# A change to a kernel

A Trainium2 kernel in Tile for eight cores. Each change is traced through the code before it is run; then its result is given, and at the end why.

## The inputs

From the reference program:

~~~python
D_MODEL = 1024
BATCH = 1
SEQ = 256
DEPTH = 2
N_META = 16
HEAD_DIM = 64
N_Q_HEADS = 8
N_KV_HEADS = 2
GROUP = N_Q_HEADS // N_KV_HEADS
ATTN_WIDTH = N_Q_HEADS * HEAD_DIM
KV_WIDTH = N_KV_HEADS * HEAD_DIM
WINDOW = 128
BLOCK = 128
CONV_CH = D_MODEL // 2
CONV_WIDTH = 31
N_BUCKETS = 32
MAX_DISTANCE = 128
D_FF = 2816
N_EXPERTS = 8
TOP_K = 2
D_EXPERT = 1408
N_DENSE = (DEPTH + 1) // 2
N_MOE = DEPTH // 2
ALPHA = (2 * DEPTH) ** 0.25
BETA = (8 * DEPTH) ** -0.25
LN_EPS = 1e-5
Q_END = ATTN_WIDTH
K_END = Q_END + KV_WIDTH
V_END = K_END + KV_WIDTH
GLU_END = V_END + 2 * CONV_CH
GA_END = GLU_END + D_MODEL
GC_END = GA_END + D_MODEL
IN_WIDTH = GC_END
kernel_name = "hybrid_swa_conformer_moe_deepnorm"
_drawn_inputs = setup_float32
def setup_float32(seed: int = 0) -> dict:
    key = jax.random.key(0)
    ks = iter(jax.random.split(key, 32))
    n = lambda shape, s: jax.random.normal(next(ks), shape, jnp.float32) * s
    D = D_MODEL
    return {
        "x": n((BATCH, SEQ, D), 1.0),
        "meta_tokens": n((N_META, D), 1.0),
        "emb_ln_g": 1.0 + n((D,), 0.02),
        "emb_ln_b": n((D,), 0.02),
        "rel_bias": n((N_BUCKETS, N_Q_HEADS), 0.5),
        "w_in": n((DEPTH, D, IN_WIDTH), D ** -0.5),
        "conv_dw": n((DEPTH, CONV_WIDTH, CONV_CH), CONV_WIDTH ** -0.5),
        "conv_b": n((DEPTH, CONV_CH), 0.02),
        "conv_ln_g": 1.0 + n((DEPTH, CONV_CH), 0.02),
        "conv_ln_b": n((DEPTH, CONV_CH), 0.02),
        "sinks": n((DEPTH, N_Q_HEADS), 0.5),
        "w_attn_proj": n((DEPTH, ATTN_WIDTH, D), ATTN_WIDTH ** -0.5),
        "w_conv_proj": n((DEPTH, CONV_CH, D), CONV_CH ** -0.5),
        "w_out": n((DEPTH, D, D), BETA * D ** -0.5),
        "ln1_g": 1.0 + n((DEPTH, D), 0.02),
        "ln1_b": n((DEPTH, D), 0.02),
        "ffn_w_gate": n((N_DENSE, D, D_FF), D ** -0.5),
        "ffn_w_up": n((N_DENSE, D, D_FF), D ** -0.5),
        "ffn_w_down": n((N_DENSE, D_FF, D), BETA * D_FF ** -0.5),
        "router": n((N_MOE, D, N_EXPERTS), D ** -0.5),
        "moe_w_gate": n((N_MOE, N_EXPERTS, D, D_EXPERT), D ** -0.5),
        "moe_w_up": n((N_MOE, N_EXPERTS, D, D_EXPERT), D ** -0.5),
        "moe_w_down": n((N_MOE, N_EXPERTS, D_EXPERT, D), BETA * D_EXPERT ** -0.5),
        "ln2_g": 1.0 + n((DEPTH, D), 0.02),
        "ln2_b": n((DEPTH, D), 0.02),
    }
def setup_float32(seed=0):
    import zlib
    import numpy as np
    out = dict(_drawn_inputs(seed))
    spreads = {}
    factors = {'conv_b': 4.655, 'conv_ln_g': 14.124, 'conv_ln_b': 14.635, 'sinks': 8.0, 'rel_bias': 2.727}
    for name, (base, spread) in spreads.items():
        noise = np.random.default_rng([zlib.crc32(name.encode()), seed]).standard_normal(out[name].shape)
        drawn = base * np.exp(spread * noise) if base else spread * noise
        out[name] = __import__('jax').numpy.asarray(drawn.astype(out[name].dtype))
    for name, factor in factors.items():
        out[name] = (out[name] * factor).astype(out[name].dtype)
    return out
def setup_inputs():
    return {k: jnp.asarray(v).astype(jnp.bfloat16) for k, v in setup_float32(0).items()}
~~~

## The kernel

This version passes the check below. Parts that the changes do not touch are left out, as marked.

~~~python
import math
import ml_dtypes
import numpy as np
import concourse.bass as bass
from concourse import mybir
BF = mybir.dt.bfloat16
F32 = mybir.dt.float32
I32 = mybir.dt.int32
AF = mybir.ActivationFunctionType
OP = mybir.AluOpType
AX = mybir.AxisListType
G8 = [list(range(8))]
ALPHA = float((2 * 2) ** 0.25)
EPS = 1e-5
MASK = -30000.0
ALL = ("core_a", "core_b", "hbm")
def input_shard_spec():
    return {
        "rel_bias": (None, ALL),
        "conv_dw": (None, None, ALL),
        "conv_b": (None, ALL),
        "conv_ln_g": (None, ALL),
# ... lines 23 to 34 left out
def _bucket(d):
    n = np.maximum(d, 0)
    nf = np.maximum(n, 1).astype(np.float32)
    large = 16 + (np.log(nf / np.float32(16)) / np.float32(np.log(128 / 16)) * 16).astype(np.int32)
    return np.where(n < 16, n, np.minimum(large, 31))
# ... lines 40 to 53 left out
def kernel(tc, ins, outs):
    nc = tc.nc
    from contextlib import ExitStack
    with ExitStack() as es:
        cp = es.enter_context(tc.tile_pool(name="const", bufs=1))
        wp = es.enter_context(tc.tile_pool(name="wts", bufs=1))
        sp = es.enter_context(tc.tile_pool(name="work", bufs=1))
        gp = es.enter_context(tc.tile_pool(name="gath", bufs=1))
        pp = es.enter_context(tc.tile_pool(name="ps", bufs=4, space=bass.MemoryType.PSUM))
        dp = es.enter_context(tc.tile_pool(name="dram", bufs=1, space=bass.MemoryType.DRAM))
        _Kernel(nc, tc, ins, outs, cp, wp, sp, gp, pp, dp).run()
class _Kernel:
    def __init__(self, nc, tc, ins, outs, cp, wp, sp, gp, pp, dp):
        self.nc, self.tc, self.ins, self.outs = nc, tc, ins, outs
        self.cp, self.wp, self.sp, self.gp, self.pp, self.dp = cp, wp, sp, gp, pp, dp
        self.ncoll = 0
    def mm_ps(self, g):
        return self.pp.tile([128, 512], F32, tag=f"mm{g}", bufs=2, name="mm")
    def st_ps(self, g):
        return self.pp.tile([128, 512], F32, tag=f"st{g}", bufs=1, name="st")
    def tp_ps(self, g, n):
        return self.pp.tile([128, n], BF, tag=f"tp{g}", bufs=1, name="tp")
    def wk(self, g, shape, dt, name, tag=None):
        return self.sp.tile(shape, dt, name=name, tag=(tag or name) + str(g))
    def rsqrt(self, out, x, a, e, p=slice(0, 128)):
        nc = self.nc
        nc.scalar.activation(out, x.bitcast(I32), AF.Exp, scale=self.seed_scale, bias=self.seedb[p])
        nc.vector.tensor_tensor(a, out, out, OP.mult)
        nc.vector.tensor_tensor(e, a, x, OP.mult)
        nc.vector.tensor_scalar(a, e, 0.375, -1.25, OP.mult, OP.add)
        nc.vector.tensor_tensor(a, a, e, OP.mult)
        nc.vector.scalar_tensor_tensor(out, a, 1.875, out, OP.add, OP.mult)
    def sig2(self, out, t, x):
        self.nc.vector.scalar_tensor_tensor(out, t, 1.0, x, OP.add, OP.mult)
    def coll(self, src, dst, inc_kw, feed=0):
# ... lines 89 to 97 left out
        while self.lazy and feed > 0:
# ... lines 99 to 101 left out
            tc.add_manual_dep(
# ... lines 103 to 106 left out
    def allgather(self, src, dims, dt, name, tag, feed):
        e = self.gp.tile([128, 8] + dims, dt, name=name, tag=tag)
        self.coll(src, e[:].rearrange("p r a b -> p r (a b)") if len(dims) == 2 else e[:],
                  dict(repeat="R p f -> S p R f"), feed)
        return e
    def interleave(self, gens):
        free = {}
        live = [[t, i, gen, None] for i, (t, gen) in enumerate(gens)]
        while live:
            ready = [e for e in live if e[3] is None or e[3] in self.flags]
            e = min(ready, key=lambda e: (max(e[0], self.flags.get(e[3], 0.0)), e[1]))
            now = max(e[0], self.flags.get(e[3], 0.0))
            e[3] = None
            self.now = now
            try:
                spec = next(e[2])
            except StopIteration:
                live.remove(e)
                continue
            for eng, cost in spec:
                if eng == "W":
                    e[3] = cost
                elif eng == "F":
                    self.flags[cost] = now
                elif eng == "L":
                    now += cost
                else:
                    now = max(now, free.get(eng, 0.0)) + cost
                    free[eng] = now
                    now += 0.15
            e[0] = now
    def load_consts(self):
        nc, ins, cp, sp = self.nc, self.ins, self.cp, self.sp
        bf = ml_dtypes.bfloat16
        eye = np.eye(128, dtype=np.float32)
        i64 = np.concatenate([np.eye(64), np.eye(64)], 0).astype(np.float32)
        packed = np.concatenate([eye[::-1], i64], 1).astype(bf)
        idc = nc.inline_tensor(eye.astype(bf), name="id_const")
        pk = nc.inline_tensor(np.ascontiguousarray(packed), name="pk_const")
        oh = nc.inline_tensor(np.ascontiguousarray(_onehot().astype(bf)), name="oh_const")
        xa = sp.tile([128, 1024], BF, name="xa", tag="gt0")
        xm = sp.tile([16, 1024], BF, name="xm", tag="part0")
        xb = sp.tile([128, 1024], BF, name="xb", tag="gt1")
        self.xs = [xa, xm, xb]
        idt = cp.tile([128, 128], BF, name="idt")
        nc.sync.dma_start(out=xa[:], in_=ins["x"][0, 0:128])
        nc.scalar.dma_start(out=xm[:], in_=ins["meta_tokens"][:, :])
        nc.scalar.dma_start(out=idt[:], in_=idc[:, :])
        rb = cp.tile([33, 1], BF, name="rb")
        nc.vector.memset(rb[:], MASK)
        ohs = sp.tile([33, 800], BF, name="ohs", tag="mact1")
        nc.scalar.dma_start(out=rb[0:32, :], in_=ins["rel_bias"][:, :])
        nc.scalar.dma_start(out=ohs[:], in_=oh[:, :])
        ve = cp.tile([16, 128], BF, name="ve")
        nc.scalar.dma_start(out=ve[0:8, :], in_=ins["emb_ln_g"].rearrange("(k p) -> k p", p=128))
        nc.scalar.dma_start(out=ve[8:16, :], in_=ins["emb_ln_b"].rearrange("(k p) -> k p", p=128))
        nc.scalar.preload_act_table_set("exp_and_others")
        self.ident = idt[:]
        self.ve = ve
        nc.sync.dma_start(out=xb[:], in_=ins["x"][0, 128:256])
        small = nc.gpsimd.dma_start
        self.seed_scale = -0.5 * math.log(2.0) / 2**23
        self.seedb = cp.tile([128, 1], F32, name="seedb")
        nc.vector.memset(self.seedb[:], 0.5 * math.log(2.0) * (127 - 0.043))
        self.ones = cp.tile([128, 128], BF, name="ones")
        nc.vector.memset(self.ones[:], 1.0)
        self.avg = cp.tile([128, 128], BF, name="avg")
        nc.vector.memset(self.avg[:], 1.0 / 1024)
        self.cavg = cp.tile([128, 1], BF, name="cavg")
        nc.vector.memset(self.cavg[:], 1.0 / 512)
        self.pk = cp.tile([128, 192], BF, name="pk")
        small(out=self.pk[:], in_=pk[:, :])
        self.rev = self.pk[:, 0:128]
        self.i64 = self.pk[:, 128:192]
        dws = []
        for l in range(2):
            d = cp.tile([16, 128], BF, name=f"dwr{l}")
            nc.gpsimd.memset(d[:], 0.0)
            dws.append(d)
        def dwload(l):
            small(out=dws[l][0:15, :], in_=ins["conv_dw"][l, 0:30].rearrange("(a b) c -> a (b c)", b=2))
            small(out=dws[l][15:16, 0:64], in_=ins["conv_dw"][l, 30:31])
        dwload(0)
        self.vt = cp.tile([96, 128], BF, name="vt")
        nc.gpsimd.memset(self.vt[:], 0.0)
        self.snk = cp.tile([1, 2], BF, name="snk")
        def vecload():
            small(out=self.snk[:], in_=ins["sinks"].rearrange("a b -> b a"))
            row = 64
            for nm in ("conv_b", "conv_ln_g", "conv_ln_b"):
                small(out=self.vt[row:row + 2, 64:128], in_=ins[nm][:, :])
                row += 2
            row = 0
            for nm in ("ln1_g", "ln1_b", "ln2_g", "ln2_b"):
                small(out=self.vt[row:row + 16, :], in_=ins[nm].rearrange("l (k p) -> (l k) p", p=128))
                row += 16
            dwload(1)
        self.vecload = vecload
        self.consts2 = (dws, ohs, rb)
    def bias_consts(self):
        nc, cp, sp = self.nc, self.cp, self.sp
        dws, ohs, rb = self.consts2
        gv = cp.tile([1, 800], BF, name="gv")
        for o, n in ((0, 512), (512, 288)):
            ps = self.st_ps(1)
            nc.tensor.matmul(ps[0:1, 0:n], lhsT=rb[:], rhs=ohs[:, o:o + n], start=True, stop=True)
            nc.scalar.copy(gv[:, o:o + n], ps[0:1, 0:n])
        gd = self.dp.tile([1, 800], BF, name="gd")
        nc.scalar.dma_start(out=gd[:], in_=gv[:])
        self.hank = cp.tile([128, 288], BF, name="hank")
        for so, n, st, do in ((0, 128, 256, 0), (512, 16, 144, 256)):
            base = gd[0:1, so:so + n]
            src = bass.AP(tensor=base.tensor, offset=base.offset, ap=[[1, 128], [st, 2], [1, n]])
            nc.gpsimd.dma_start(out=self.hank[:, do:do + 2 * n].rearrange("p (a b) -> p a b", a=2), in_=src)
        self.vecload()
    def bias_mats(self):
        nc, cp = self.nc, self.cp
        ps = self.st_ps(1)
        nc.tensor.matmul(ps[:, 0:288], lhsT=self.rev, rhs=self.hank[:], start=True, stop=True)
        self.bm = [cp.tile([128, 144], BF, name="bm0"), cp.tile([128, 272], BF, name="bm1")]
        nc.scalar.copy(self.bm[0][:, 0:16], ps[:, 256:272])
        nc.scalar.copy(self.bm[0][:, 16:144], ps[:, 0:128])
        nc.scalar.copy(self.bm[1][:, 0:16], ps[:, 272:288])
        nc.scalar.copy(self.bm[1][:, 16:144], ps[:, 128:256])
        nc.scalar.copy(self.bm[1][:, 144:272], ps[:, 0:128])
    def vec_consts(self):
        nc, cp = self.nc, self.cp
        ps = self.tp_ps(1, 96)
        nc.tensor.transpose(ps[:, 0:96], self.vt[:], self.ident[0:96, 0:96])
        self.vec = cp.tile([128, 96], F32, name="vec")
        nc.vector.tensor_copy(self.vec[:], ps[:, 0:96])
        self.cvh = cp.tile([128, 4], F32, name="cvh")
        nc.vector.tensor_scalar(self.cvh[:], self.vec[:, 66:70], 0.5, None, OP.mult)
        self.avec = cp.tile([128, 64], F32, name="avec")
        nc.vector.tensor_scalar(self.avec[:], self.vec[:, 0:64], ALPHA, None, OP.mult)
    def conv_consts(self, l):
        nc, cp = self.nc, self.cp
        dws, _, _ = self.consts2
        ps = self.tp_ps(1, 16)
        nc.tensor.transpose(ps[:, 0:16], dws[l][:], self.ident[0:16, 0:16])
        col = cp.tile([128, 16], F32, name=f"dwc{l}")
        nc.vector.tensor_scalar(col[:], ps[:, 0:16], 0.5, None, OP.mult)
        dg = cp.tile([128, 16, 64], BF, name=f"diag{l}")
# ... lines 250 to 256 left out
    def load_weights(self):
        nc, tc, ins, wp = self.nc, self.tc, self.ins, self.wp
        pid = nc.sync.partition_id()
        kv = pid // 4
# ... lines 261 to 263 left out
        def later(size, out, in_):
            self.lazy.append((size, lambda: dma(out=out, in_=in_)))
        chain = []
        def now(size, out, in_):
            d = dma(out=out, in_=in_)
            if len(chain) >= 4:
                tc.add_manual_dep(
                    d.ins, chain[-4].ins.name,
                    mybir.DependencyInfo(mybir.DependencyClass.Sync, mybir.DependencyReason.DATA),
                    reason="short weight queue",
                )
            chain.append(d)
        def win(l, put):
            t = wp.tile([128, 8, 576], BF, name=f"win{l}")
            src = ins["w_in"][l].rearrange("(k p) f -> p k f", p=128)
            o = 0
            for st, n in ((pid * 64 + 768, 64), (pid * 64 + 1280, 64), (kv * 64 + 512, 64), (kv * 64 + 640, 64),
                          (pid * 64, 64), (pid * 128 + 1792, 128), (pid * 128 + 2816, 128)):
                put(n * 2 / 128 * 0.73, t[:, :, o:o + n], src[:, :, bass.ds(st, n)])
                o += n
            self.win.append(t)
        def proj(l, put):
            t = wp.tile([128, 8, 128], BF, name=f"wac{l}")
            put(0.73, t[0:64], ins["w_attn_proj"][l].rearrange("(r d) f -> d r f", d=64))
            put(0.73, t[64:128], ins["w_conv_proj"][l].rearrange("(r d) f -> d r f", d=64))
            self.wac.append(t)
            t = wp.tile([128, 1, 1024], BF, name=f"wo{l}")
            put(0.75, t[:, 0], ins["w_out"][l])
            self.wo.append(t)
        win(0, now)
        proj(0, now)
        self.fg = wp.tile([128, 8, 384], BF, name="fg")
        self.fu = wp.tile([128, 8, 384], BF, name="fu")
        self.fd = wp.tile([128, 3, 1024], BF, name="fd")
        for t, nm in ((self.fg, "ffn_w_gate"), (self.fu, "ffn_w_up")):
            nc.gpsimd.memset(t[:, :, 352:384], 0.0)
            src = ins[nm][0].rearrange("(k p) f -> p k f", p=128)
            for k in (0, 4):
                now(1.09, t[:, k:k + 4, 0:352], src[:, k:k + 4])
        nc.gpsimd.memset(self.fd[96:128, 2, :], 0.0)
        now(1.59, self.fd[:, 0:2, :], ins["ffn_w_down"][0, 0:256].rearrange("(k p) f -> p k f", p=128))
        now(0.6, self.fd[0:96, 2, :], ins["ffn_w_down"][0, 256:352])
        win(1, now)
        proj(1, later)
        self.rt = wp.tile([128, 8, 8], BF, name="rt")
        now(0.1, self.rt[:], ins["router"][0].rearrange("(k p) e -> p k e", p=128))
        self.mg = wp.tile([128, 8, 1408], BF, name="mg")
        self.mu = wp.tile([128, 8, 1408], BF, name="mu")
        self.md = wp.tile([128, 11, 1024], BF, name="md")
        for k in range(8):
            for t, nm in ((self.mg, "moe_w_gate"), (self.mu, "moe_w_up")):
                src = ins[nm][0, 0].rearrange("(k p) f -> p k f", p=128)
                later(1.09, t[:, k:k + 1], src[:, k:k + 1])
        src = ins["moe_w_down"][0, 0].rearrange("(k p) f -> p k f", p=128)
        for k in range(11):
            later(0.8, self.md[:, k:k + 1], src[:, k:k + 1])
    def embed(self, g):
        nc, gp, cp = self.nc, self.gp, self.cp
        xa, xm, xb = self.xs
        if g == 0:
            vps = self.tp_ps(0, 96)
            nc.tensor.transpose(vps[:, 0:16], self.ve[:], self.ident[0:16, 0:16])
            self.vece = cp.tile([128, 16], F32, name="vece")
        vec = self.vece
        T = 144 if g == 0 else 128
        h = self.h[g] = gp.tile([128, 8, T], BF, name=f"hin{g}", tag=f"eQ{g}")
        def rstd(mv, rs, n):
            self.rsqrt(rs[0:n, 0:1], rs[0:n, 1:2], rs[0:n, 2:3], rs[0:n, 3:4], slice(0, n))
        def act_stats(x, n, nm):
            mv = self.wk(g, [128, 2], F32, "mv" + nm)
            rs = self.wk(g, [128, 4], F32, "ers" + nm)
            junk = self.wk(1, [128, 1024], BF, "junk", tag="part")
            nc.scalar.activation(junk[0:n], x[0:n, :], AF.Copy, scale=1.0 / 1024, accum_out=mv[0:n, 0:1])
            nc.scalar.activation(junk[0:n], x[0:n, :], AF.Square, scale=1.0 / 32, accum_out=rs[0:n, 2:3])
            return mv, rs
        def act_finish(mv, rs, n):
            nc.vector.tensor_tensor(rs[0:n, 3:4], mv[0:n, 0:1], mv[0:n, 0:1], OP.mult)
            nc.vector.scalar_tensor_tensor(rs[0:n, 1:2], rs[0:n, 2:3], EPS, rs[0:n, 3:4], OP.add, OP.subtract)
            rstd(mv, rs, n)
        def norm(x, mv, rs, n):
            nc.vector.tensor_scalar(x[0:n, :], x[0:n, :], mv[0:n, 0:1], rs[0:n, 0:1], OP.subtract, OP.mult)
        def big(x, c0, k):
            ps = self.tp_ps(g, 512)
            for j in range(4):
                nc.tensor.transpose(ps[:, j * 128:j * 128 + 128], x[:, (k + j) * 128:(k + j + 1) * 128], self.ident)
            for j in range(4):
                kk = k + j
                o = h[:, kk, c0:c0 + 128]
                if j % 2:
                    nc.scalar.activation(o, ps[:, j * 128:j * 128 + 128], AF.Identity, bias=vec[:, 8 + kk:9 + kk],
                                         scale=vec[:, kk:kk + 1])
                else:
                    nc.vector.tensor_scalar(o, ps[:, j * 128:j * 128 + 128], vec[:, kk:kk + 1], vec[:, 8 + kk:9 + kk],
                                            OP.mult, OP.add)
        m = 18 if g == 0 else 16
        if g == 0:
            mvm, rsm = act_stats(xm, 16, "m")
            mv = self.wk(0, [128, 2], F32, "mv")
            rs = self.wk(0, [128, 4], F32, "ers")
            bs = self.wk(0, [128, 2, 6], F32, "bs")
            for i in range(2):
                nc.vector.bn_stats(bs[:, i, :], xa[:, i * 512:(i + 1) * 512])
            nc.vector.bn_aggr(mv[:], bs[:])
            nc.vector.tensor_scalar(rs[:, 1:2], mv[:, 1:2], EPS, None, OP.add)
            yield (("D", 1.4),)
            rstd(mv, rs, 128)
            norm(xa, mv, rs, 128)
            nc.vector.tensor_copy(vec[:], vps[:, 0:16])
            act_finish(mvm, rsm, 16)
            norm(xm, mvm, rsm, 16)
            yield (("A", 0.2), ("D", 1.6))
            for k in (0, 4):
                big(xa, 16, k)
                yield (("P", 0.5), ("D", 0.7))
            ps = self.tp_ps(0, 128)
            for k in range(8):
                nc.tensor.transpose(ps[:, k * 16:k * 16 + 16], xm[0:16, k * 128:(k + 1) * 128], self.ident[0:16, 0:16])
            hm = self.wk(0, [128, 8, 16], F32, "hm", tag="z")
            c = lambda i: vec[:, i:i + 8].unsqueeze(2).broadcast_to([128, 8, 16])
            nc.vector.tensor_tensor(hm[:], ps[:, 0:128].rearrange("p (k n) -> p k n", n=16), c(0), OP.mult)
            nc.vector.tensor_tensor(h[:, :, 0:16], hm[:], c(8), OP.add)
            yield (("P", 0.2), ("D", 0.6))
        else:
            mv, rs = act_stats(xb, 128, "b")
            yield (("A", 2.1),)
            act_finish(mv, rs, 128)
            norm(xb, mv, rs, 128)
            yield (("D", 1.6),)
            for k in (0, 4):
                big(xb, 0, k)
                yield (("P", 0.5), ("D", 0.7))
    def own_embed(self, g):
        m = 18 if g == 0 else 16
        hs = self.gp.tile([128, 8, m], F32, name=f"hs0{g}", tag=f"hs{g}", bufs=2)
        for d0, w, base in (((2, 16, 16), (0, 2, 0)) if g == 0 else ((0, 16, 0),)):
            self.nc.vector.tensor_scalar(hs[:, :, d0:d0 + w], self.h[g][:, :, bass.ds(self.pidv * w + base, w)], ALPHA,
                                         None, OP.mult)
        self.hs[g] = hs
    def hk(self, l, g, k, real=False):
        h = self.h[g]
        if l == 0:
            return h[:, k, :]
        return h[:, :, k, 2:18] if (real and g == 0) else h[:, :, k, :]
    def own_ln(self, g, ps, scale, hs, n, gi, bi, name, last=False):
        nc, gp = self.nc, self.gp
        z = self.wk(g, [128, 8, n], F32, f"z{n}", tag="z")
        zb = self.wk(g, [128, 2, 8, n], BF, f"zb{n}", tag="zb2")
        nc.vector.scalar_tensor_tensor(z[:], ps.rearrange("p (k n) -> p k n", n=n), scale, hs, OP.mult, OP.add)
        nc.scalar.activation(zb[:, 1], z[:], AF.Square)
        nc.vector.tensor_copy(zb[:, 0], z[:])
        st = self.st_ps(g)
        sv = st[:, 0:2 * n].rearrange("p (a n) -> p a n", a=2)
# ... lines 416 to 426 left out
        nc.scalar.activation(r, x.bitcast(I32), AF.Exp, scale=self.seed_scale, bias=self.seedb[:])
# ... lines 428 to 438 left out
    def keep_h(self, g):
        _, z, (name, n, bi) = self.ln_res[g]
        hn = self.gp.tile([128, 8, n], F32, name=name, tag=f"hs{g}", bufs=2)
        self.nc.vector.scalar_tensor_tensor(
            hn[:], z[:], ALPHA, self.avec[:, bi:bi + 8].unsqueeze(2).broadcast_to([128, 8, n]), OP.mult, OP.add
        )
        self.hs[g] = hn
    def mixer(self, l, g):
        nc, sp, gp = self.nc, self.sp, self.gp
        S = self.S[l]
        W = self.win[l]
        T = 144 if g == 0 else 128
        t0 = 0 if g == 0 else 144
        off = 16 if (l == 1 and g == 0) else 0
        Tq = T - off
        mixed = l == 1 and g == 0
        inter = l == 0 and g == 0
        rj = lambda ap, j: ap.rearrange("p (r j) -> p r j", j=j)
        def nat(dst, d0, src):
            if not mixed:
                return [(dst[:, d0:d0 + T], src)]
            s = rj(src, 18)
            return [(rj(dst[:, d0 + 16:d0 + 144], 16), s[:, :, 2:18]), (rj(dst[:, d0:d0 + 16], 2), s[:, :, 0:2])]
        def proj(ps, c0, n, real=False):
            t = ps if l == 0 else rj(ps, 18 if (mixed and not real) else 16)
            for k in range(8):
                nc.tensor.matmul(t, lhsT=W[:, k, c0:c0 + n], rhs=self.hk(l, g, k, real), start=k == 0, stop=k == 7)
        pv, pk = self.mm_ps(g), self.mm_ps(g)
        proj(pv[:, 0:T], 0, 128)
        proj(pk[:, 0:T], 128, 128)
        yield (("P", 0.8),)
        th = self.wk(g, [64, 144], F32, "th")
        nc.scalar.activation(th[:, 0:T], pv[64:128, 0:T], AF.Tanh, scale=0.5)
        X, kv, V = S["X"], S["kv"], S["V"]
        for (d, s), (_, t) in zip(nat(X[0:64], 30 + t0, pv[0:64, 0:T]), nat(X[0:64], 30 + t0, th[:, 0:T])):
            self.sig2(d, t, s)
        nc.scalar.copy(X[64:128, 29 + t0:29 + t0 + T], X[0:64, 30 + t0:30 + t0 + T])
        for d, s in nat(kv, t0, pk[:, 0:T]):
            nc.vector.tensor_copy(d, s)
        pq, pg = self.mm_ps(g), self.mm_ps(g)
        proj(pq[0:64, 0:Tq], 256, 64, True)
        hi = slice(64, 128)
        tp = self.tp_ps(g, 128)
        vsrc = kv[hi, t0:t0 + T]
        if g == 0:
            nc.tensor.transpose(tp[0:16, 0:64], vsrc[:, 0:16], self.ident[hi, 64:128])
            nc.tensor.transpose(tp[:, 64:128], vsrc[:, 16:144], self.ident[hi, 64:128])
        else:
            nc.tensor.transpose(tp[:, 0:64], vsrc, self.ident[hi, 64:128])
        qT = self.wk(g, [64, 144], BF, "qT")
        nc.scalar.activation(qT[:, 0:Tq], pq[0:64, 0:Tq], AF.Copy, scale=0.125)
        if g == 0:
            nc.scalar.copy(V[0:16, 0, :], tp[0:16, 0:64])
            nc.scalar.copy(V[:, 1, :], tp[:, 64:128])
        else:
            nc.scalar.copy(V[:, 2, :], tp[:, 0:64])
        yield (("P", 0.8), ("A", 0.6), ("F", f"kv{l}{g}"), ("W", f"kv{l}0"))
        for j in range(2):
            proj(pg[:, j * Tq:(j + 1) * Tq], 320 + 128 * j, 128, True)
        tg = self.wk(g, [128, 2, 144], F32, "tg")
        if inter:
            for j in range(2):
                t3, p1 = rj(tg[:, j, :], 18), pg[:, j * 144:(j + 1) * 144]
                nc.scalar.activation(t3[:, :, 2:18], rj(p1[:, 16:144], 16), AF.Tanh, scale=0.5)
                nc.scalar.activation(t3[:, :, 0:2], rj(p1[:, 0:16], 2), AF.Tanh, scale=0.5)
        else:
            nc.scalar.activation(tg[:, :, 0:Tq], pg[:, 0:2 * Tq].rearrange("p (a b) -> p a b", a=2), AF.Tanh, scale=0.5)
        yield (("P", 1.2),)
        if l == 0 and g == 0:
            yield (("W", "diag"),)
        c0 = t0 + off
        ps = self.mm_ps(g)
        for i in range(15):
            nc.tensor.matmul(ps[64:128, 0:Tq], lhsT=self.diag[l][:, i, :], rhs=X[:, 2 * i + c0:2 * i + c0 + Tq],
                             start=i == 0, stop=False)
        nc.tensor.matmul(ps[64:128, 0:Tq], lhsT=self.diag[l][0:64, 15, :], rhs=X[0:64, 30 + c0:30 + c0 + Tq],
                         start=False, stop=True)
        yield (("P", 1.4),)
        zc = self.wk(g, [128, 144], F32, "zc")
        cb = self.vec[hi, 64 + l:65 + l]
        zb = self.wk(g, [128, 2, 144], BF, "zb")
        nc.vector.tensor_scalar(zb[hi, 0, 0:Tq], ps[hi, 0:Tq], cb, None, OP.add)
        nc.scalar.activation(zb[hi, 1, 0:Tq], ps[hi, 0:Tq], AF.Square, bias=cb)
        nc.vector.tensor_scalar(zc[hi, 0:Tq], ps[hi, 0:Tq], cb, None, OP.add)
        ns = 2 if inter else 1
        st = self.st_ps(g)
        for a in range(2):
            nc.tensor.matmul(st[:, a * ns:a * ns + 1], lhsT=zb[hi, a, Tq - 128:Tq], rhs=self.cavg[hi, :], start=True, stop=True)
            if inter:
                nc.tensor.matmul(st[0:16, 2 * a + 1:2 * a + 2], lhsT=zb[hi, a, 0:16], rhs=self.cavg[hi, :], start=True, stop=True)
        yield (("D", 0.3), ("P", 0.2))
        if inter:
            sb = self.cst0
            nc.vector.tensor_copy(sb[:, 0:4:2], st[:, 0:4:2])
            nc.vector.tensor_copy(sb[0:16, 1:4:2], st[0:16, 1:4:2])
        else:
            sb = self.wk(g, [128, 2], F32, "cst")
            nc.vector.tensor_copy(sb[:], st[:, 0:2])
        sg = self.allgather(sb[:], [2 * ns], F32, f"sg{l}{g}", f"csg{g}", 1.5)
        self.flags[f"sg{l}{g}"] = self.now + 2.3
        if l == 0 and g == 0:
            yield (("W", "bias"),)
        send = self.wk(g, [128, 144], BF, "send")
        nk = 144 if g == 0 else 272
        real_dst, meta_dst = send[:, 0:128], None
        if inter:
            s3 = rj(send[:, :], 18)
            real_dst, meta_dst = s3[:, :, 2:18], s3[:, :, 0:2]
        tiles = [(16 - off if g == 0 else 0, 128, nk)]
        if inter:
            tiles.append((0, 16, 16))
        tail = [None]
        for q0, nq, nkk in tiles:
            sc = self.mm_ps(g)
            nc.tensor.matmul(sc[0:nq, 0:nkk], lhsT=qT[:, q0:q0 + nq], rhs=kv[0:64, 0:nkk], start=True, stop=False)
            bm = self.bm[g][:, 0:nkk] if nq == 128 else self.bm[0][:, 16:32]
            nc.tensor.matmul(sc[0:nq, 0:nkk], lhsT=self.ident[:, 0:nq], rhs=bm, start=False, stop=True)
            nc.tensor.matmul(sc[0:nq, nkk:nkk + 1], lhsT=self.ones[0:1, 0:nq], rhs=self.snk[:, l:l + 1], start=True, stop=True)
            yield (("P", 0.4),)
            nm = self.wk(g, [128, 1], F32, "nm")
            nc.vector.tensor_reduce(nm[0:nq], sc[0:nq, 0:nkk + 1], AX.X, OP.max, negate=True)
            P = self.wk(g, [128, 273], BF, "P")
            sm = self.wk(g, [128, 1], F32, "sm")
            nc.scalar.activation(P[0:nq, 0:nkk + 1], sc[0:nq, 0:nkk + 1], AF.Exp, bias=nm[0:nq], accum_out=sm[0:nq])
            yield (("D", 0.3), ("A", 0.4))
            nc.vector.reciprocal(sm[0:nq], sm[0:nq])
# ... lines 565 to 568 left out
            if nkk > 144:
                chunks.append((2, 144, 128))
            tp = self.tp_ps(g, 384)
            PT = self.wk(g, [128, 3, 128], BF, "PT")
            for c, o, n in chunks:
# ... lines 574 to 576 left out
            if len(chunks) > 1:
                nc.scalar.copy(PT[:, 1:len(chunks), :], tp[:, 128:128 * len(chunks)].rearrange("p (a b) -> p a b", b=128))
            po = self.st_ps(g)
            for i, (c, o, n) in enumerate(chunks):
                nc.tensor.matmul(po[0:64, 0:nq], lhsT=V[0:n, c, :], rhs=PT[0:n, c, 0:nq], start=i == 0,
                                 stop=i == len(chunks) - 1)
            yield (("A", 0.3), ("P", 0.3))
            if nq == 128:
                nc.scalar.copy(real_dst[0:64], rj(po[0:64, 0:128], 16) if inter else po[0:64, 0:128])
            else:
                nc.scalar.copy(meta_dst[0:64], rj(po[0:64, 0:16], 2))
        if l == 0:
            self.own_embed(g)
        else:
            self.keep_h(g)
        yield (("A", 0.2), ("W", f"sg{l}{g}"))
        q = self.wk(g, [128, 7, ns], F32, f"cq{ns}", tag="cq")
        nc.vector.tensor_reduce(q[:, 0:2].rearrange("p a b -> p (a b)"), sg[:].rearrange("p r f -> p f r"), AX.X, OP.add)
        nc.vector.tensor_tensor(q[:, 2], q[:, 0], q[:, 0], OP.mult)
        nc.vector.scalar_tensor_tensor(q[:, 3], q[:, 1], EPS, q[:, 2], OP.add, OP.subtract)
        self.rsqrt(q[:, 4], q[:, 3], q[:, 5], q[:, 6])
        yield (("D", 0.5), ("A", 0.2), ("D", 0.8))
        st = self.st_ps(g)
        for a, row in ((0, 0), (1, 4)):
            o = a * Tq
            nc.tensor.matmul(st[hi, o + Tq - 128:o + Tq], lhsT=q[:, row, 0:1].broadcast_to([128, 64]), rhs=self.identf[:],
                             start=True, stop=True)
            if inter:
                nc.tensor.matmul(st[hi, o:o + 16], lhsT=q[0:16, row, 1:2].broadcast_to([16, 64]),
                                 rhs=self.identf[0:16, 0:16], start=True, stop=True)
        yield (("P", 0.6),)
        m2 = self.wk(g, [128, 144], F32, "cm2")
        v = (hi, slice(0, Tq))
        nc.vector.tensor_tensor(zc[v], zc[v], st[hi, 0:Tq], OP.subtract)
        nc.vector.tensor_tensor(zc[v], zc[v], st[hi, Tq:2 * Tq], OP.mult)
        nc.scalar.activation(m2[v], zc[v], AF.Tanh, scale=self.cvh[hi, l:l + 1], bias=self.cvh[hi, 2 + l:3 + l])
# ... lines 613 to 645 left out
    def down(self, l, g, act, wd, nb, T, name):
        nc, gp = self.nc, self.gp
        n8 = T // 8
        part = self.wk(g, [128, 8, 8, n8], BF, f"part{T}", tag="part")
# ... lines 650 to 664 left out
        e = gp.tile([128, 8, T], BF, name=name, tag=f"eP{g}")
        self.coll(part[:].rearrange("p s k n -> p s (k n)"), e[:], dict(rearrange="R p S f -> S p R f"), 1.5)
        yield (("D", 0.6), ("L", 2.2))
        ps = self.mm_ps(g)
# ... lines 669 to 672 left out
    def after(self, l, g, n):
        yield from self.own_ln(g, self.down_ps[g], 1.0, self.hs[g][:], n, 32 + 8 * l, 48 + 8 * l, f"h2{l}{g}", l == 1)
        self.ln_res[g] = self.ln_out
        hb = self.ln_out[0]
        if l == 0:
            self.h[g] = self.allgather(hb[:].rearrange("p k n -> p (k n)"), [8, n], BF, f"e6{l}{g}", f"eQ{g}", 1.5)
            yield (("L", 2.2),)
        else:
            yield from self.store(g, hb)
    def ffn(self, g):
        nc = self.nc
        T = 144 if g == 0 else 128
        act = self.wk(g, [128, 3, T], BF, f"fact{T}", tag="fact")
        pg, pu = self.mm_ps(g), self.mm_ps(g)
        t = self.wk(g, [128, 3 * T], F32, f"ft{T}", tag="ft")
        for ps, w in ((pg, self.fg), (pu, self.fu)):
# ... lines 689 to 701 left out
    def route(self, g, z):
# ... lines 703 to 705 left out
        ps = self.st_ps(g)
# ... lines 707 to 713 left out
        nc.scalar.activation(ex, lg, AF.Exp, bias=s[:, 0:1])
# ... lines 715 to 719 left out
        cg = gp.tile([128, 8], F32, name=f"cg{g}")
        self.coll(cw, cg[:], dict(repeat="R p f -> S (R p) f"))
        self.cw[g] = cg
    def moe(self, g):
# ... lines 724 to 726 left out
        T = 128
# ... lines 728 to 756 left out
    def store(self, g, hb):
        nc, gp = self.nc, self.gp
        ps = self.tp_ps(g, 1024)
        for k in range(8):
            nc.tensor.transpose(ps[0:16, k * 128:(k + 1) * 128], hb[:, k, :], self.ident)
        o = self.wk(g, [16, 1024], BF, "o", tag="part")
        nc.vector.tensor_copy(o[:, 0:512], ps[0:16, 0:512])
        nc.scalar.copy(o[:, 512:1024], ps[0:16, 512:1024])
        e = gp.tile([128, 1024], BF, name=f"e6o{g}", tag=f"eQ{g}")
        self.coll(o[:], e[:], dict(repeat="R p f -> S (R p) f"))
        nc.sync.dma_start(out=self.outs[0][0, g * 128:(g + 1) * 128, :], in_=e[:])
        yield (("L", 2.0),)
    def group(self, g):
        yield from self.embed(g)
        yield from self.mixer(0, g)
        yield from self.ffn(g)
        yield from self.mixer(1, g)
        if g == 0:
            while self.lazy:
                self.lazy.pop(0)[1]()
        yield from self.moe(g)
    def consts(self):
        nc, cp = self.nc, self.cp
        self.vec_consts()
        yield (("P", 0.1), ("D", 0.3))
        self.conv_consts(0)
        yield (("P", 0.1), ("D", 0.1), ("G", 2.0), ("F", "diag"))
        yield (("L", 2.0),)
        self.bias_mats()
        yield (("P", 0.3), ("A", 0.7), ("F", "bias"))
        yield (("L", 4.0),)
        self.conv_consts(1)
        yield (("D", 0.1),)
        yield (("L", 25.0),)
        self.rtf = cp.tile([128, 8, 8], F32, name="rtf")
        nc.scalar.copy(self.rtf[:], self.rt[:])
    def run(self):
        nc, tc, cp, gp = self.nc, self.tc, self.cp, self.gp
        E = mybir.EngineType
        self.flags = {}
        self.now = 0.0
        self.diag = []
        self.h, self.hs, self.cw, self.ln_res, self.down_ps = ([None, None] for _ in range(5))
        with tc.manual_schedule(engines={E.PE, E.Activation, E.DVE}):
# ... lines 801 to 803 left out
            self.cst0 = cp.tile([128, 4], F32, name="cst0")
            nc.vector.memset(self.cst0[:], 0.0)
            self.S = []
            for l in range(2):
                self.S.append({
                    "X": gp.tile([128, 304], BF, name=f"X{l}"),
                    "kv": gp.tile([128, 272], BF, name=f"kv{l}"),
                    "V": gp.tile([128, 3, 64], BF, name=f"V{l}"),
                })
                nc.vector.memset(self.S[l]["X"][:, 0:30], 0.0)
            self.identf = cp.tile([128, 128], F32, name="identf")
            nc.gpsimd.tensor_copy(self.identf[:], self.ident)
            self.bias_consts()
            self.interleave([(3.0, self.group(0)), (7.0, self.group(1)), (8.5, self.consts())])
~~~

## The check

Each version is built for the chip and then run in the instruction-level simulator with its race detector on. The run must end, and the outputs must be finite and agree with the reference within bounds. A version can fail by a data race, a semaphore race, a deadlock, NaN or inf, wrong values, a read of memory that it has not written, or a refusal by the build. The simulator fills memory that was never written with NaN and refuses most reads of bytes that still belong to an earlier tile. Tile gives a tile its slot at its first write; tiles of one tag take their slots in the order in which the code first writes them, while other ready work may be reordered; a deadlock over slots is found when the kernel is built.

## Change 1, to the kernel above

~~~diff
--- before.py
+++ after.py
@@ -149,21 +149,22 @@
         xb = sp.tile([128, 1024], BF, name="xb", tag="gt1")
         self.xs = [xa, xm, xb]
         idt = cp.tile([128, 128], BF, name="idt")
-        nc.sync.dma_start(out=xa[:], in_=ins["x"][0, 0:128])
-        nc.scalar.dma_start(out=xm[:], in_=ins["meta_tokens"][:, :])
-        nc.scalar.dma_start(out=idt[:], in_=idc[:, :])
+        nc.scalar.preload_act_table_set("exp_and_others")
         rb = cp.tile([33, 1], BF, name="rb")
         nc.vector.memset(rb[:], MASK)
         ohs = sp.tile([33, 800], BF, name="ohs", tag="mact1")
-        nc.scalar.dma_start(out=rb[0:32, :], in_=ins["rel_bias"][:, :])
-        nc.scalar.dma_start(out=ohs[:], in_=oh[:, :])
         ve = cp.tile([16, 128], BF, name="ve")
-        nc.scalar.dma_start(out=ve[0:8, :], in_=ins["emb_ln_g"].rearrange("(k p) -> k p", p=128))
-        nc.scalar.dma_start(out=ve[8:16, :], in_=ins["emb_ln_b"].rearrange("(k p) -> k p", p=128))
-        nc.scalar.preload_act_table_set("exp_and_others")
+        put = nc.sync.dma_start
+        put(out=xa[:], in_=ins["x"][0, 0:128])
+        put(out=xm[:], in_=ins["meta_tokens"][:, :])
+        put(out=idt[:], in_=idc[:, :])
+        put(out=rb[0:32, :], in_=ins["rel_bias"][:, :])
+        put(out=ohs[:], in_=oh[:, :])
+        put(out=ve[0:8, :], in_=ins["emb_ln_g"].rearrange("(k p) -> k p", p=128))
+        put(out=ve[8:16, :], in_=ins["emb_ln_b"].rearrange("(k p) -> k p", p=128))
+        put(out=xb[:], in_=ins["x"][0, 128:256])
         self.ident = idt[:]
         self.ve = ve
-        nc.sync.dma_start(out=xb[:], in_=ins["x"][0, 128:256])
         small = nc.gpsimd.dma_start
         self.seed_scale = -0.5 * math.log(2.0) / 2**23
         self.seedb = cp.tile([128, 1], F32, name="seedb")
@@ -181,14 +182,14 @@
         dws = []
         for l in range(2):
             d = cp.tile([16, 128], BF, name=f"dwr{l}")
-            nc.gpsimd.memset(d[:], 0.0)
+            nc.vector.memset(d[:], 0.0)
             dws.append(d)
         def dwload(l):
             small(out=dws[l][0:15, :], in_=ins["conv_dw"][l, 0:30].rearrange("(a b) c -> a (b c)", b=2))
             small(out=dws[l][15:16, 0:64], in_=ins["conv_dw"][l, 30:31])
         dwload(0)
         self.vt = cp.tile([96, 128], BF, name="vt")
-        nc.gpsimd.memset(self.vt[:], 0.0)
+        nc.vector.memset(self.vt[:], 0.0)
         self.snk = cp.tile([1, 2], BF, name="snk")
         def vecload():
             small(out=self.snk[:], in_=ins["sinks"].rearrange("a b -> b a"))
@@ -296,11 +297,11 @@
         self.fu = wp.tile([128, 8, 384], BF, name="fu")
         self.fd = wp.tile([128, 3, 1024], BF, name="fd")
         for t, nm in ((self.fg, "ffn_w_gate"), (self.fu, "ffn_w_up")):
-            nc.gpsimd.memset(t[:, :, 352:384], 0.0)
+            nc.vector.memset(t[:, :, 352:384], 0.0)
             src = ins[nm][0].rearrange("(k p) f -> p k f", p=128)
             for k in (0, 4):
                 now(1.09, t[:, k:k + 4, 0:352], src[:, k:k + 4])
-        nc.gpsimd.memset(self.fd[96:128, 2, :], 0.0)
+        nc.vector.memset(self.fd[96:128, 2, :], 0.0)
         now(1.59, self.fd[:, 0:2, :], ins["ffn_w_down"][0, 0:256].rearrange("(k p) f -> p k f", p=128))
         now(0.6, self.fd[0:96, 2, :], ins["ffn_w_down"][0, 256:352])
         win(1, now)
@@ -327,23 +328,15 @@
         vec = self.vece
         T = 144 if g == 0 else 128
         h = self.h[g] = gp.tile([128, 8, T], BF, name=f"hin{g}", tag=f"eQ{g}")
-        def rstd(mv, rs, n):
-            self.rsqrt(rs[0:n, 0:1], rs[0:n, 1:2], rs[0:n, 2:3], rs[0:n, 3:4], slice(0, n))
-        def act_stats(x, n, nm):
-            mv = self.wk(g, [128, 2], F32, "mv" + nm)
-            rs = self.wk(g, [128, 4], F32, "ers" + nm)
-            junk = self.wk(1, [128, 1024], BF, "junk", tag="part")
-            nc.scalar.activation(junk[0:n], x[0:n, :], AF.Copy, scale=1.0 / 1024, accum_out=mv[0:n, 0:1])
-            nc.scalar.activation(junk[0:n], x[0:n, :], AF.Square, scale=1.0 / 32, accum_out=rs[0:n, 2:3])
-            return mv, rs
-        def act_finish(mv, rs, n):
-            nc.vector.tensor_tensor(rs[0:n, 3:4], mv[0:n, 0:1], mv[0:n, 0:1], OP.mult)
-            nc.vector.scalar_tensor_tensor(rs[0:n, 1:2], rs[0:n, 2:3], EPS, rs[0:n, 3:4], OP.add, OP.subtract)
-            rstd(mv, rs, n)
-        def norm(x, mv, rs, n):
-            nc.vector.tensor_scalar(x[0:n, :], x[0:n, :], mv[0:n, 0:1], rs[0:n, 0:1], OP.subtract, OP.mult)
+        def stats(x, mv, i):
+            bs = self.wk(g, [128, 2, 6], F32, "bs")
+            for j in range(2):
+                nc.vector.bn_stats(bs[:, j, :], x[:, j * 512:(j + 1) * 512])
+            nc.vector.bn_aggr(mv[:, :, i], bs[:])
+        def norm(x, n, i):
+            nc.vector.tensor_scalar(x[0:n, :], x[0:n, :], mv[0:n, 0, i:i + 1], rs[0:n, 1, i:i + 1], OP.subtract, OP.mult)
         def big(x, c0, k):
-            ps = self.tp_ps(g, 512)
+            ps = self.tp_ps(g, 512) if k == 0 else self.pp.tile([128, 512], BF, tag=f"mm{g}", bufs=2, name="mmt")
             for j in range(4):
                 nc.tensor.transpose(ps[:, j * 128:j * 128 + 128], x[:, (k + j) * 128:(k + j + 1) * 128], self.ident)
             for j in range(4):
@@ -355,26 +348,28 @@
                 else:
                     nc.vector.tensor_scalar(o, ps[:, j * 128:j * 128 + 128], vec[:, kk:kk + 1], vec[:, 8 + kk:9 + kk],
                                             OP.mult, OP.add)
-        m = 18 if g == 0 else 16
+        ns = 2 if g == 0 else 1
+        mv = self.wk(g, [128, 2, ns], F32, "mv")
+        rs = self.wk(g, [128, 4, ns], F32, "ers")
         if g == 0:
-            mvm, rsm = act_stats(xm, 16, "m")
-            mv = self.wk(0, [128, 2], F32, "mv")
-            rs = self.wk(0, [128, 4], F32, "ers")
-            bs = self.wk(0, [128, 2, 6], F32, "bs")
-            for i in range(2):
-                nc.vector.bn_stats(bs[:, i, :], xa[:, i * 512:(i + 1) * 512])
-            nc.vector.bn_aggr(mv[:], bs[:])
-            nc.vector.tensor_scalar(rs[:, 1:2], mv[:, 1:2], EPS, None, OP.add)
-            yield (("D", 1.4),)
-            rstd(mv, rs, 128)
-            norm(xa, mv, rs, 128)
+            nc.vector.memset(mv[:], 1.0)
+            junk = self.wk(1, [16, 1024], BF, "junk", tag="part")
+            nc.scalar.activation(junk[:], xm[:], AF.Copy, scale=1.0 / 1024, accum_out=mv[0:16, 0, 1:2])
+            nc.scalar.activation(junk[:], xm[:], AF.Square, scale=1.0 / 32, accum_out=rs[0:16, 3, 1:2])
+            stats(xa, mv, 0)
+            nc.vector.tensor_tensor(rs[0:16, 2, 1:2], mv[0:16, 0, 1:2], mv[0:16, 0, 1:2], OP.mult)
+            nc.vector.tensor_tensor(mv[0:16, 1, 1:2], rs[0:16, 3, 1:2], rs[0:16, 2, 1:2], OP.subtract)
+        else:
+            stats(xb, mv, 0)
+        nc.vector.tensor_scalar(rs[:, 0], mv[:, 1], EPS, None, OP.add)
+        self.rsqrt(rs[:, 1], rs[:, 0], rs[:, 2], rs[:, 3])
+        if g == 0:
             nc.vector.tensor_copy(vec[:], vps[:, 0:16])
-            act_finish(mvm, rsm, 16)
-            norm(xm, mvm, rsm, 16)
-            yield (("A", 0.2), ("D", 1.6))
+            norm(xa, 128, 0)
+            norm(xm, 16, 1)
+            yield (("D", 4.8),)
             for k in (0, 4):
                 big(xa, 16, k)
-                yield (("P", 0.5), ("D", 0.7))
             ps = self.tp_ps(0, 128)
             for k in range(8):
                 nc.tensor.transpose(ps[:, k * 16:k * 16 + 16], xm[0:16, k * 128:(k + 1) * 128], self.ident[0:16, 0:16])
@@ -382,13 +377,12 @@
             c = lambda i: vec[:, i:i + 8].unsqueeze(2).broadcast_to([128, 8, 16])
             nc.vector.tensor_tensor(hm[:], ps[:, 0:128].rearrange("p (k n) -> p k n", n=16), c(0), OP.mult)
             nc.vector.tensor_tensor(h[:, :, 0:16], hm[:], c(8), OP.add)
-            yield (("P", 0.2), ("D", 0.6))
+            self.bias_consts()
+            yield (("P", 0.5), ("D", 1.4))
         else:
-            mv, rs = act_stats(xb, 128, "b")
-            yield (("A", 2.1),)
-            act_finish(mv, rs, 128)
-            norm(xb, mv, rs, 128)
-            yield (("D", 1.6),)
+            yield (("D", 2.2),)
+            norm(xb, 128, 0)
+            yield (("D", 0.5),)
             for k in (0, 4):
                 big(xb, 0, k)
                 yield (("P", 0.5), ("D", 0.7))
@@ -465,19 +459,43 @@
                 nc.tensor.matmul(t, lhsT=W[:, k, c0:c0 + n], rhs=self.hk(l, g, k, real), start=k == 0, stop=k == 7)
         pv, pk = self.mm_ps(g), self.mm_ps(g)
         proj(pv[:, 0:T], 0, 128)
+        yield (("P", 1.0),)
         proj(pk[:, 0:T], 128, 128)
-        yield (("P", 0.8),)
         th = self.wk(g, [64, 144], F32, "th")
         nc.scalar.activation(th[:, 0:T], pv[64:128, 0:T], AF.Tanh, scale=0.5)
         X, kv, V = S["X"], S["kv"], S["V"]
         for (d, s), (_, t) in zip(nat(X[0:64], 30 + t0, pv[0:64, 0:T]), nat(X[0:64], 30 + t0, th[:, 0:T])):
             self.sig2(d, t, s)
         nc.scalar.copy(X[64:128, 29 + t0:29 + t0 + T], X[0:64, 30 + t0:30 + t0 + T])
+        yield (("P", 1.0), ("F", f"x{l}{g}"), ("W", f"x{l}0"))
         for d, s in nat(kv, t0, pk[:, 0:T]):
             nc.vector.tensor_copy(d, s)
-        pq, pg = self.mm_ps(g), self.mm_ps(g)
+        if l == 0 and g == 0:
+            yield (("W", "diag"),)
+        hi = slice(64, 128)
+        c0 = t0 + off
+        ps = self.mm_ps(g)
+        for i in range(15):
+            nc.tensor.matmul(ps[64:128, 0:Tq], lhsT=self.diag[l][:, i, :], rhs=X[:, 2 * i + c0:2 * i + c0 + Tq],
+                             start=i == 0, stop=False)
+        nc.tensor.matmul(ps[64:128, 0:Tq], lhsT=self.diag[l][0:64, 15, :], rhs=X[0:64, 30 + c0:30 + c0 + Tq],
+                         start=False, stop=True)
+        yield (("P", 1.9),)
+        zc = self.wk(g, [128, 144], F32, "zc")
+        cb = self.vec[hi, 64 + l:65 + l]
+        zb = self.wk(g, [128, 2, 144], BF, "zb")
+        nc.vector.tensor_scalar(zb[hi, 0, 0:Tq], ps[hi, 0:Tq], cb, None, OP.add)
+        nc.scalar.activation(zb[hi, 1, 0:Tq], ps[hi, 0:Tq], AF.Square, bias=cb)
+        nc.vector.tensor_scalar(zc[hi, 0:Tq], ps[hi, 0:Tq], cb, None, OP.add)
+        pq = self.mm_ps(g)
         proj(pq[0:64, 0:Tq], 256, 64, True)
-        hi = slice(64, 128)
+        yield (("P", 1.0),)
+        ns = 2 if inter else 1
+        st = self.st_ps(g)
+        for a in range(2):
+            nc.tensor.matmul(st[:, a * ns:a * ns + 1], lhsT=zb[hi, a, Tq - 128:Tq], rhs=self.cavg[hi, :], start=True, stop=True)
+            if inter:
+                nc.tensor.matmul(st[0:16, 2 * a + 1:2 * a + 2], lhsT=zb[hi, a, 0:16], rhs=self.cavg[hi, :], start=True, stop=True)
         tp = self.tp_ps(g, 128)
         vsrc = kv[hi, t0:t0 + T]
         if g == 0:
@@ -492,41 +510,6 @@
             nc.scalar.copy(V[:, 1, :], tp[:, 64:128])
         else:
             nc.scalar.copy(V[:, 2, :], tp[:, 0:64])
-        yield (("P", 0.8), ("A", 0.6), ("F", f"kv{l}{g}"), ("W", f"kv{l}0"))
-        for j in range(2):
-            proj(pg[:, j * Tq:(j + 1) * Tq], 320 + 128 * j, 128, True)
-        tg = self.wk(g, [128, 2, 144], F32, "tg")
-        if inter:
-            for j in range(2):
-                t3, p1 = rj(tg[:, j, :], 18), pg[:, j * 144:(j + 1) * 144]
-                nc.scalar.activation(t3[:, :, 2:18], rj(p1[:, 16:144], 16), AF.Tanh, scale=0.5)
-                nc.scalar.activation(t3[:, :, 0:2], rj(p1[:, 0:16], 2), AF.Tanh, scale=0.5)
-        else:
-            nc.scalar.activation(tg[:, :, 0:Tq], pg[:, 0:2 * Tq].rearrange("p (a b) -> p a b", a=2), AF.Tanh, scale=0.5)
-        yield (("P", 1.2),)
-        if l == 0 and g == 0:
-            yield (("W", "diag"),)
-        c0 = t0 + off
-        ps = self.mm_ps(g)
-        for i in range(15):
-            nc.tensor.matmul(ps[64:128, 0:Tq], lhsT=self.diag[l][:, i, :], rhs=X[:, 2 * i + c0:2 * i + c0 + Tq],
-                             start=i == 0, stop=False)
-        nc.tensor.matmul(ps[64:128, 0:Tq], lhsT=self.diag[l][0:64, 15, :], rhs=X[0:64, 30 + c0:30 + c0 + Tq],
-                         start=False, stop=True)
-        yield (("P", 1.4),)
-        zc = self.wk(g, [128, 144], F32, "zc")
-        cb = self.vec[hi, 64 + l:65 + l]
-        zb = self.wk(g, [128, 2, 144], BF, "zb")
-        nc.vector.tensor_scalar(zb[hi, 0, 0:Tq], ps[hi, 0:Tq], cb, None, OP.add)
-        nc.scalar.activation(zb[hi, 1, 0:Tq], ps[hi, 0:Tq], AF.Square, bias=cb)
-        nc.vector.tensor_scalar(zc[hi, 0:Tq], ps[hi, 0:Tq], cb, None, OP.add)
-        ns = 2 if inter else 1
-        st = self.st_ps(g)
-        for a in range(2):
-            nc.tensor.matmul(st[:, a * ns:a * ns + 1], lhsT=zb[hi, a, Tq - 128:Tq], rhs=self.cavg[hi, :], start=True, stop=True)
-            if inter:
-                nc.tensor.matmul(st[0:16, 2 * a + 1:2 * a + 2], lhsT=zb[hi, a, 0:16], rhs=self.cavg[hi, :], start=True, stop=True)
-        yield (("D", 0.3), ("P", 0.2))
         if inter:
             sb = self.cst0
             nc.vector.tensor_copy(sb[:, 0:4:2], st[:, 0:4:2])
@@ -535,9 +518,8 @@
             sb = self.wk(g, [128, 2], F32, "cst")
             nc.vector.tensor_copy(sb[:], st[:, 0:2])
         sg = self.allgather(sb[:], [2 * ns], F32, f"sg{l}{g}", f"csg{g}", 1.5)
-        self.flags[f"sg{l}{g}"] = self.now + 2.3
-        if l == 0 and g == 0:
-            yield (("W", "bias"),)
+        self.flags[f"sg{l}{g}"] = self.now + 3.0
+        yield (("P", 0.3), ("A", 0.3), ("F", f"kv{l}{g}"), ("W", f"kv{l}0" if l or g else "bias"))
         send = self.wk(g, [128, 144], BF, "send")
         nk = 144 if g == 0 else 272
         real_dst, meta_dst = send[:, 0:128], None
@@ -585,6 +567,17 @@
                 nc.scalar.copy(real_dst[0:64], rj(po[0:64, 0:128], 16) if inter else po[0:64, 0:128])
             else:
                 nc.scalar.copy(meta_dst[0:64], rj(po[0:64, 0:16], 2))
+        pg = self.mm_ps(g)
+        for j in range(2):
+            proj(pg[:, j * Tq:(j + 1) * Tq], 320 + 128 * j, 128, True)
+        tg = self.wk(g, [128, 2, 144], F32, "tg")
+        if inter:
+            for j in range(2):
+                t3, p1 = rj(tg[:, j, :], 18), pg[:, j * 144:(j + 1) * 144]
+                nc.scalar.activation(t3[:, :, 2:18], rj(p1[:, 16:144], 16), AF.Tanh, scale=0.5)
+                nc.scalar.activation(t3[:, :, 0:2], rj(p1[:, 0:16], 2), AF.Tanh, scale=0.5)
+        else:
+            nc.scalar.activation(tg[:, :, 0:Tq], pg[:, 0:2 * Tq].rearrange("p (a b) -> p a b", a=2), AF.Tanh, scale=0.5)
         if l == 0:
             self.own_embed(g)
         else:
@@ -813,5 +806,4 @@
                 nc.vector.memset(self.S[l]["X"][:, 0:30], 0.0)
             self.identf = cp.tile([128, 128], F32, name="identf")
             nc.gpsimd.tensor_copy(self.identf[:], self.ident)
-            self.bias_consts()
-            self.interleave([(3.0, self.group(0)), (7.0, self.group(1)), (8.5, self.consts())])
+            self.interleave([(3.2, self.group(0)), (9.5, self.group(1)), (9.0, self.consts())])
~~~

### Trace

1. Hunks in order.
- load_consts: loads move to `put = nc.sync.dma_start`; the table preload moves up; memsets of `dws` and `vt` move from gpsimd to vector.
- load_weights: memsets of the `fg`/`fu` pads and of `fd[96:128, 2, :]` move to vector.
- embed: `mv` is [128,2,ns], `rs` [128,4,ns]; g=1 gets bn_stats; `junk` (tag part1) becomes [16,1024]; the second `big` uses a BF tile of tag mm{g}; two yields go; `bias_consts()` (st1, `gd`, `hank`, `vecload`) now runs in group 0's embed.
- mixer: `pv`/`pk` are split by a yield; flag `x{l}{g}` is added; conv moves before `pq`; V transposes and `qT` follow the st matmuls; `pg`/`tg` move after attention; the waits on `kv` and `bias` merge.
- run: start times become 3.2, 9.5 and 9.0.

2. Loads. Does a fill land over loaded bytes? `nc.vector.memset(rb[:], MASK)` stays before `put(out=rb[0:32, :]...)`, and row 32 keeps MASK. The memsets of `dws` and `vt` precede their `small(...)` loads in code, so Tile orders these overlapping writes. The pad columns 352:384 are disjoint from `0:352`, and `fd[96:128, 2]` from `fd[0:96, 2]`. All are SBUF fills, legal on VectorE. The loads are plain copies without a cast, which the Trainium skill's DMA page allows from SP.

3. Statistics, g=0. Does `rs[:, 0] = mv[:, 1] + EPS` read unwritten bytes? `nc.vector.memset(mv[:], 1.0)` fills 128x2x2. `bn_aggr(mv[:, :, 0], bs[:])` then writes column 0 (mean, var). ACT writes `mv[0:16, 0, 1:2]`, and the subtract writes `mv[0:16, 1, 1:2]` from `rs[0:16, 3, 1:2]` (ACT) and `rs[0:16, 2, 1:2]` (DVE). Rows 16:128 of column 1 hold variance 1.0, a finite dummy. `rsqrt` writes `rs[:,1]`, then `rs[:,2]`, then `rs[:,3]`, each before reading it.

4. Might the 1.0 be added into the meta mean? The earlier version gave `accum_out` an unfilled `mv` and produced finite values, so the output replaces what was there. With g=1, ns=1, `stats` writes both rows of `mv[:, :, 0]`. `norm` takes `mv[0:n, 0, i:i+1]` and `rs[0:n, 1, i:i+1]`, [n,1] F32 scalars: mean and rstd in the right places.

5. Embed PSUM, g=0. tp0 (one slot): `vps` is read by `tensor_copy(vec[:], vps...)` before `big(xa,16,0)`; that tile is read within `big`; the last `ps` follows. The k=4 tile is BF [128,512], 1 KiB, inside a 2 KiB mm0 bank, read in the same call. Banks: mm 2x2, st 2, tp 2, giving 8 as before.

6. Do names exist when the generators reach them? By the `interleave` arithmetic:
- g0 at 3.2: D 4.8, resumes 8.15. There it runs `big` and `bias_consts()`; P ends 8.65, D 10.2; resumes 10.35.
- consts at 9.0: `vec_consts` reads `vt`, whose loads were issued at 8.15 by `vecload`. P 9.1, D 10.5; resumes 10.65.
- g1 at 9.5: reads `self.vece`, created at 3.2. D 12.7; resumes 12.85.
- g0 at 10.35: `pv`, P 11.35; resumes 11.5.
- consts at 10.65: `conv_consts(0)`; P 11.45, D 12.8, G 14.95; flag diag=15.1.
- g0 at 11.5: `pk`, X; flag x00=12.65; then it waits for diag until 15.1.
- g1 at 12.85, 13.5 and 15.0: norm and two `big`; resumes 16.5.
- g0 at 15.1: conv, P 17.4; resumes 17.55.
- g1 at 16.5: `pv`, P 18.4; resumes 18.55.
- consts at 17.1: `bias_mats`; P 18.7, A 19.55; flag bias=19.7.

7. Group 1 has no wait on diag or bias of its own. Its conv comes after 18.55, while `conv_consts(0)` was issued at 10.65; its scores come later still, while `bias_mats` was issued at 17.1. Both names exist in code order, and the data dependencies hold the engines.

8. Flags. `("F", f"x{l}{g}"), ("W", f"x{l}0")` sets x00 before group 0 waits on it. Group 1's conv reads X columns 144 to 301; group 0 writes 30 to 173 (upper half 29 to 172), so x00 covers the halo. Its scores need kv 0:144 and V chunks 0 and 1; kv00 is set only after the step that issues the V copies. Group 0's own wait on bias closes with 19.7. No wait is left without a setter.

9. Slots of mm{g} in the mixer up to pg: pv, pk, conv ps, pq, sc (twice when inter), pg. The conv ps takes pv's slot after `sig2`; pq takes pk's after the kv copy; sc takes the conv slot after `zc`; the second sc takes pq's after `qT`; pg takes the first sc's after its Exp. Each release precedes the new first write in code, so the in-order PE, ACT and DVE streams form no cycle here.

10. Shared st1 and tp1. Group 1 holds `po` (st1) over a yield; a `bias_mats` landing there would wait for an ACT copy queued behind its own copies. Step 6 puts `bias_mats` at 17.1, before any `po`. `bias_consts` uses and drains st1 at 8.15. `conv_consts(1)` uses tp1 near 24; the V transposes' tp1 tile is drained within the step that fills it (some PT lines are left out).

11. Statistics st bank: each matmul is a lone start/stop group, now beside transposes in the separate tp bank. `zb` is written before the st matmuls; `qT` before sc; `tg` before the left-out tail.

12. `rtf`: consts resumes near 49 or later to write it. Bias moves to 19.7, but group 0 waits on the same flag, and its mixer steps and the sg flag (+3.0 against +2.3) did not shrink, so the margin before `route` should not close. The route lines are partly left out.

13. Tags: `junk` in part1 has no reader; `ohs` (mact1) is last read at 8.15; `xa`, `xb` and `xm` are last read in embed. Growth is tens of bytes.

14. No fault follows from the printed lines. The riskiest new access is group 1's `self.diag[0]` and `self.bm[1]` without a wait of its own, closed by `self.interleave([(3.2, ...), (9.5, ...), (9.0, ...)])` with the times in step 6. The forecast is a pass, with residual doubt in the left-out lines of `coll` and `route`.

Verdict before the run: it passes the check (chance of passing: 86 in 100).

### Result

The version passed the check.

## Why change 1 passed

A near version read memory that it had not written, or went out of bounds:

~~~text
concourse.bass_interp.WorkerFailure: Worker process crashed during simulation: 1 (exit code 1), 2 (exit code 1), 3 (exit code 1), 4 (exit code 1), 5 (exit code 1), 7 (exit code 1), 8 (exit code 1)
Worker 1 raised RuntimeError: Attempt to read data for sbuf tensor X1_199 (id: 39) accessed memory that's partially uninitialized
(The other workers' errors are in this exception's `raised`, and on stderr.)
~~~

From that version to this one:

~~~diff
--- before.py
+++ after.py
@@ -468,5 +468,5 @@
             self.sig2(d, t, s)
         nc.scalar.copy(X[64:128, 29 + t0:29 + t0 + T], X[0:64, 30 + t0:30 + t0 + T])
-        yield (("P", 1.0),)
+        yield (("P", 1.0), ("F", f"x{l}{g}"), ("W", f"x{l}0"))
         for d, s in nat(kv, t0, pk[:, 0:T]):
             nc.vector.tensor_copy(d, s)
~~~

The place most easily broken is the convolution halo between the two token groups. For group 1, `c0` is 144, and the taps read `X[:, 2 * i + c0:2 * i + c0 + Tq]`, columns 144 to 301 over all taps. Group 1 itself writes only from `30 + t0` = 174 (173 in the upper half). Columns 144 to 173 come from group 0's writes, 30 to 173 (upper half 29 to 172).

The old kernel ran the convolution after `("W", f"kv{l}0")`, so group 0's X writes already stood earlier in the code. Moving it ahead of that wait needs a new one: `("F", f"x{l}{g}"), ("W", f"x{l}0")`. `interleave` sets the flag only once group 0 has issued its writes, and does not resume group 1 before that. Tile then sees write before read.

The near version differs only in this yield, and fails with `X1_199 ... partially uninitialized`: layer 1's X. In the printed lines every other X1 column that is read is written earlier by the reading group or by the memset of columns 0 to 29, so the columns are the halo, and group 1 had overtaken group 0. In layer 0 group 0 writes X at 11.5 and group 1's convolution follows 18.55, so that layer is ordered even without the flag. The deciding rule, that a read must follow its writer in the issued code, comes from the code and the message.

On a chip. No chip run of this version is shown, and a pass in the simulator leaves that open.

The trace in hindsight. Step 8 decided it: it counted the halo and named the flag that covers it. It spoke only of `x00`, though the near run failed in X1, where `x10` matters.

Step 14 called `self.diag[0]` and `self.bm[1]` "the riskiest new access"; the near run shows it is layer 1's X halo. Nor was that access new: in the old kernel too only group 0 waited on `diag` and `bias`.

Step 9's "pg takes the first sc's after its Exp" holds only when `inter`; with a single sc, pg takes pq's slot, already read by `qT`.

The step 6 times recount correctly. The pass settles the doubts about `rtf` (step 12) and st1 and tp1 (step 10) for the simulator; steps 10, 12 and 14 leaned on left-out lines.

To carry over. When a block moves ahead of a cross-group wait in hand-interleaved code, list what it reads from the other group, and check in every layer that a new wait follows the writes of those columns.
